# A change to a kernel

A Trainium2 kernel in raw Bass. Each change is traced through the code before it is run; then its result is given, and at the end why.

## The inputs

From the reference program:

~~~python
D_MODEL = 2048
BATCH = 1
SEQ = 256
DEPTH = 1
CHUNK = 64
Q_BLOCK = 128
HEAD_DIM = 128
FOX_HEADS = 6
FOX_W = FOX_HEADS * HEAD_DIM
DIFF_HEADS = 4
DIFF_DIM = 64
DIFF_VDIM = 2 * DIFF_DIM
DIFF_QK_W = DIFF_HEADS * 2 * DIFF_DIM
DIFF_W = DIFF_HEADS * DIFF_VDIM
SWA_HEADS = 6
SWA_KV_HEADS = 2
SWA_REP = SWA_HEADS // SWA_KV_HEADS
SWA_W = SWA_HEADS * HEAD_DIM
SWA_KV_W = SWA_KV_HEADS * HEAD_DIM
SWA_WINDOW = 128
WINDOW_CHUNKS = SWA_WINDOW // CHUNK
REL_BUCKETS = 32
REL_MAX_DIST = 128
REL_HEADS = DIFF_HEADS + SWA_HEADS
D_FF = -(-8 * D_MODEL // (3 * 256)) * 256
N_BRANCH = 3
EPS = 1e-6
NEG = -1e30
SPLIT_SIZES = [FOX_W, FOX_W, FOX_W, FOX_HEADS,
               DIFF_QK_W, DIFF_QK_W, DIFF_W,
               SWA_W, SWA_KV_W, SWA_KV_W]
IN_W = sum(SPLIT_SIZES)
SPLIT_POINTS = [int(v) for v in np.cumsum(SPLIT_SIZES)[:-1]]
kernel_name = "hybrid_gated_fox_diff_swa_block"
_drawn_inputs = setup_inputs
def setup_inputs(seed: int = 0) -> dict:
    key = jax.random.key(seed)
    ks = jax.random.split(key, 24)
    def nrm(k, shape, scale):
        return jax.random.normal(k, shape, jnp.float32) * scale
    L, D = DEPTH, D_MODEL
    return {
        "x": nrm(ks[0], (BATCH, SEQ, D), 1.0),
        "w_in": nrm(ks[1], (L, D, IN_W), D ** -0.5),
        "b_forget": 2.0 + nrm(ks[2], (L, FOX_HEADS), 0.5),
        "lambda_q1": nrm(ks[3], (L, DIFF_DIM), 0.1),
        "lambda_k1": nrm(ks[4], (L, DIFF_DIM), 0.1),
        "lambda_q2": nrm(ks[5], (L, DIFF_DIM), 0.1),
        "lambda_k2": nrm(ks[6], (L, DIFF_DIM), 0.1),
        "diff_subln_g": 1.0 + nrm(ks[7], (L, DIFF_VDIM), 0.02),
        "swa_sinks": nrm(ks[8], (L, SWA_HEADS), 0.5),
        "rel_bias_table": nrm(ks[9], (REL_BUCKETS, REL_HEADS), 0.5),
        "w_branch_fox": nrm(ks[10], (L, FOX_W, D), FOX_W ** -0.5),
        "w_branch_diff": nrm(ks[11], (L, DIFF_W, D), DIFF_W ** -0.5),
        "w_branch_swa": nrm(ks[12], (L, SWA_W, D), SWA_W ** -0.5),
        "w_gate": nrm(ks[13], (L, D, N_BRANCH * D), D ** -0.5),
        "b_gate": nrm(ks[14], (L, N_BRANCH * D), 0.02),
        "w_out": nrm(ks[15], (L, D, D), D ** -0.5),
        "norm_mix_g": 1.0 + nrm(ks[16], (L, D), 0.02),
        "norm_ffn_g": 1.0 + nrm(ks[17], (L, D), 0.02),
        "w_ffn_gate": nrm(ks[18], (L, D, D_FF), D ** -0.5),
        "w_ffn_up": nrm(ks[19], (L, D, D_FF), D ** -0.5),
        "w_ffn_down": nrm(ks[20], (L, D_FF, D), D_FF ** -0.5),
        "norm_final_g": 1.0 + nrm(ks[21], (D,), 0.02),
    }
def setup_inputs(seed=0):
    import zlib
    import numpy as np
    out = dict(_drawn_inputs(seed))
    spreads = {}
    factors = {'lambda_q1': 4.603,
     'lambda_k1': 3.342,
     'lambda_q2': 64.0,
     'diff_subln_g': 6.039,
     'swa_sinks': 64.0,
     'b_gate': 8.0,
     'norm_mix_g': 3.323,
     'norm_ffn_g': 4.182,
     'norm_final_g': 7.631}
    for name, (base, spread) in spreads.items():
        noise = np.random.default_rng([zlib.crc32(name.encode()), seed]).standard_normal(out[name].shape)
        drawn = base * np.exp(spread * noise) if base else spread * noise
        out[name] = __import__('jax').numpy.asarray(drawn.astype(out[name].dtype))
    for name, factor in factors.items():
        out[name] = (out[name] * factor).astype(out[name].dtype)
    return out
~~~

## The kernel

This version passes the check below. Parts that the changes do not touch are left out, as marked.

~~~python
from contextlib import ExitStack
import numpy as np
import concourse.bass as bass
from concourse import mybir
F32 = mybir.dt.float32
F32R = mybir.dt.float32r
ALU = mybir.AluOpType
ACT = mybir.ActivationFunctionType
AX = mybir.AxisListType
P = 128
SEQ = 256
HALVES = SEQ // P
D = 2048
EPS = 1e-6
NEG = -1e30
HD = 128
FOX, DIFF, SWA, SWA_KV = 6, 4, 6, 2
FOX_Q, FOX_K, FOX_V, FOX_F = 0, FOX * HD, 2 * FOX * HD, 3 * FOX * HD
DIFF_Q = FOX_F + FOX
DIFF_K, DIFF_V = DIFF_Q + DIFF * HD, DIFF_Q + 2 * DIFF * HD
SWA_Q = DIFF_Q + 3 * DIFF * HD
SWA_K = SWA_Q + SWA * HD
SWA_V = SWA_K + SWA_KV * HD
IN_W = SWA_V + SWA_KV * HD
LAM_INIT = 0.8 - 0.6 * 1.0
CHUNK = 64
BUCKETS, MAX_DIST = 32, 128
REL_HEADS = DIFF + SWA
RELS = 3 * P - 1
PWS = [DIFF_Q // 5] * 6 + [470] * 4
PWS += [IN_W - sum(PWS)]
PB = len(PWS)
PCOL = [sum(PWS[:b]) for b in range(PB)]
REST = IN_W - DIFF_Q
CB = 512
NCB = D // CB
BRANCHES = 3
D_FF = 5632
FB = D_FF // CB
GATE_PAIR, BRANCH_PAIR = (0, 1, 0), (1, 0, 1)
PROJ_PAIR, INPUT_PAIR = (1, 0), (1, 0, 2, 3)
KT = D // P
BU = KT // 2
U_GATE = PB * BU
GATE_UNITS = (BRANCHES + 1) * BU
U_OUT = U_GATE + NCB * GATE_UNITS
U_FFN = U_OUT + NCB * BU
FFN_UNITS = 3 * BU
U_FFN1 = U_FFN + 2 * BU
U_TAIL = U_FFN1 + (FB - 1) * FFN_UNITS
UNITS = U_TAIL + BU
RING = 4
RAW = 4
BRANCH_K = (FOX, DIFF, SWA)
BRANCH_UNITS = [(b, k) for b in range(BRANCHES) for k in range(0, BRANCH_K[b], 2)]
TURN_M = NCB
TURN_X = 2 * NCB
TURN_A = 3 * NCB
NITEMS = FOX + DIFF + SWA
NMAPS = FOX + 2 * DIFF + SWA
STEP_AT = [47, 50, 53, 56, 59, 62, 74, 77, 80, 83, 90, 92, 95, 97, 99, 102, 104, 107]
BIAS_AT, FORGET_AT = 40, 40
class At:
    def __init__(self, i, j=None, stride=0):
        self.i, self.j, self.stride = i, j, stride
    def plus(self, k):
        return At(self.i + k, self.j, self.stride)
    def count(self, per=1, times=1, plus=0):
        base = times * (self.i // per) + plus
        return base if self.j is None else self.j * (times * self.stride // per) + base
class Lin:
    def __init__(self, base, j=None, step=0):
        self.base, self.j, self.step = base, j, step
    def plus(self, k):
        v = self.base + k
        return v if self.j is None else self.j * self.step + v
def attention_items():
    items, m = [], 0
# ... lines 79 to 89 left out
def build(nc, x_d, w_in, b_forget, lq1, lk1, lq2, lk2, subln_g, sinks, rel_table, w_fox, w_diff, w_swa,
          w_gate, b_gate, w_out, mix_g, ffn_g, w_fg, w_fu, w_fd, final_g, consts, onehot, out_d):
    scratch = nc.dram_tensor("rel_rows", (REL_HEADS, RELS), F32, kind="Internal").ap()
    items = attention_items()
    with ExitStack() as ctx:
        def sb(name, shape, dt=F32, where=ctx):
            return where.enter_context(nc.sbuf_tensor(name, shape, dt))
        def sem(name):
            return ctx.enter_context(nc.semaphore(name))
# ... lines 99 to 103 left out
        raw = sb("raw", [P, RAW, 4, CB])
        w_hi = sb("w_hi", [P, RING, 2, CB], F32R)
        w_lo = sb("w_lo", [P, RING, 2, CB], F32R)
        ident = sb("ident", [P, P])
# ... lines 108 to 114 left out
        with ExitStack() as late:
            gate = sb("gate", [P, BRANCHES, HALVES, CB], where=late)
            gbias = sb("gbias", [P, BRANCHES, CB], where=late)
            sb("spare", [P, HALVES * DIFF_Q - 3 * BRANCHES * CB], where=late)
            mT_hi = sb("mT_hi", [P, KT, SEQ], F32R, where=late)
            mT_lo = sb("mT_lo", [P, KT, SEQ], F32R, where=late)
            merged = sb("merged", [P, HALVES, CB], where=late)
        with ExitStack() as last:
            silu = sb("silu", [P, HALVES, CB], where=last)
            hidden = sb("hidden", [P, HALVES, CB], where=last)
            sq_junk = sb("sq_junk", [P, 2, CB], where=last)
            fin_g = sb("fin_g", [P, D], where=last)
        x = xbuf[:, :].rearrange("p (h d) -> p h d", h=HALVES)
        def proj(h, c, n=P):
            if isinstance(c, int) and c >= DIFF_Q:
                return proj_rest[:, h, c - DIFF_Q:c - DIFF_Q + n]
            return proj_fox[:, h, bass.ds(c, n)]
        anti = cst[:, 0:128]
        neg_tri = cst[:, 128:640].rearrange("p (t q) -> p t q", t=2)
        mask_fox, mask_diff, mask_swa = (cst[:, 640 + 256 * i:896 + 256 * i] for i in range(3))
        btf = bt[:, :, :].rearrange("p h k -> p (h k)")
        oh = btf[0:BUCKETS, 0:RELS]
        rows = btf[0:REL_HEADS, 384:384 + RELS]
# ... lines 138 to 147 left out
        def cols(n):
            used[0] += n
            return stat[:, used[0] - n:used[0]]
# ... lines 151 to 160 left out
        acc = [[ctx.enter_context(nc.psum_tensor(f"acc{p}{h}", [P, CB], F32)) for h in range(HALVES)]
               for p in range(4)]
        x_landed = [sem(f"x_landed{n}") for n in range(NCB)]
        x_again = sem("x_again")
        ident_landed = sem("ident_landed")
        small_landed = sem("small_landed")
        prep_landed = sem("prep_landed")
        gains_turned, gains_ready = sem("gains_turned"), sem("gains_ready")
        rows_ready, rows_stored, flipped_landed = sem("rows_ready"), sem("rows_stored"), sem("flipped_landed")
        raw_landed = [sem(f"raw_landed{i}") for i in range(RAW)]
        bias_landed = [sem(f"bias_landed{b}") for b in range(BRANCHES)]
        hi_ready, lo_ready, unit_used = sem("hi_ready"), sem("lo_ready"), sem("unit_used")
        turned, turned_hi, turned_lo = sem("turned"), sem("turned_hi"), sem("turned_lo")
        proj_act, proj_dve = sem("proj_act"), sem("proj_dve")
        squared, var_ready, root_ready, rstd_ready = (sem(n) for n in ("squared", "var_ready", "root_ready", "rstd_ready"))
        vec_made, bt_turned, bt_ready = sem("vec_made"), sem("bt_turned"), sem("bt_ready")
        z_saved, gate_ready, branch_read, merge_step, m_ready = (
            sem(n) for n in ("z_saved", "gate_ready", "branch_read", "merge_step", "m_ready"))
        x_added, silu_ready, hidden_ready = (
            sem(n) for n in ("x_added", "silu_ready", "hidden_ready"))
        out_ready, out_stored, fin_landed = sem("out_ready"), sem("out_stored"), sem("fin_landed")
        dve_step, act_step = sem("dve_step"), sem("act_step")
        lam_dots, lam_exps, zf_ready, ez_ready, logf_ready, negc_made, negc_ready = (
            sem(n) for n in ("lam_dots", "lam_exps", "zf_ready", "ez_ready", "logf_ready", "negc_made", "negc_ready"))
        at_T, at_Tev, at_S, at_max, at_exp, at_norm, at_PT, at_PTev, at_PV, at_hi, at_lo = (
            sem(n) for n in ("at_T", "at_Tev", "at_S", "at_max", "at_exp", "at_norm", "at_PT", "at_PTev",
# ... lines 187 to 189 left out
        block = ctx.enter_context(nc.Block())
        def k_tiles(w):
            return w[0, :, :].rearrange("(t p) n -> p t n", p=P)
        @block.sync
        def _(sp):
            xv = x_d[0, :, :].rearrange("(h p) d -> p h d", p=P)
            def chunk(u, w, k, cols_, width=CB, part=None):
                slot = (u.i // 2) % RAW
                if u.i // 2 >= RAW and not (part and part[0]):
                    sp.wait_ge(lo_ready, u.count(plus=2 - 2 * RAW))
                first, tiles = part or (0, 4)
                sp.dma_start(raw[:, slot, first:first + tiles, 0:width], k_tiles(w)[:, k:k + tiles, cols_])\
                    .then_inc(raw_landed[slot], 32 * tiles // 4)
            def load_proj(u, col, width):
                for c in range(4):
                    chunk(u.plus(2 * c), w_in, 4 * c, bass.ds(col, width), width)
            for n in range(NCB):
                sp.dma_start(x[:, :, n * CB:(n + 1) * CB], xv[:, :, n * CB:(n + 1) * CB]).then_inc(x_landed[n], 16)
                if n in (0, 3):
                    chunk(At(n // 3 * 2), w_in, n // 3 * 4, bass.ds(0, PWS[0]), PWS[0])
            for c in (2, 3):
                chunk(At(2 * c), w_in, 4 * c, bass.ds(0, PWS[0]), PWS[0])
            with sp.Fori(0, 5) as j:
                load_proj(At(BU, j, BU), j * PWS[0] + PWS[0], PWS[0])
            with sp.Fori(0, 4) as j:
                load_proj(At(6 * BU, j, BU), j * PWS[6] + PCOL[6], PWS[6])
            load_proj(At(10 * BU), PCOL[10], PWS[10])
            def load_gates(u, n, first):
                for b in range(BRANCHES):
                    for c in range(4):
                        chunk(u.plus(BU * b + 2 * c), w_gate, 4 * c, bass.ds(n * CB + b * D, CB))
                    if not first:
                        sp.wait_ge(z_saved, Lin(2 * (b + 1) - 2 * BRANCHES, n, 2 * BRANCHES).plus(0))
                    elif b == 0:
                        sp.wait_ge(at_lo, FOX)
                    bg = b_gate[0:1, bass.ds(n * CB + b * D, CB)].broadcast_to([P, CB])
                    sp.dma_start(gbias[:, b, :], bg).then_inc(bias_landed[b], 16)
                tiles = [(w, k) for w, kt in zip((w_fox, w_diff, w_swa), BRANCH_K) for k in range(0, kt, 2)]
                for c in range(4):
# ... lines 229 to 235 left out
            load_gates(At(U_GATE), 0, True)
            sp.wait_ge(at_lo, NITEMS)
            for n in range(NCB):
                sp.dma_start(x[:, :, n * CB:(n + 1) * CB], xv[:, :, n * CB:(n + 1) * CB]).then_inc(x_again, 16)
            with sp.Fori(1, NCB) as n:
                load_gates(At(U_GATE, n, GATE_UNITS), n, False)
# ... lines 242 to 247 left out
            def load_down(u, f):
                for c in range(NCB):
                    slot = (u.i // 2 + c) % RAW
                    sp.wait_ge(lo_ready, u.count(plus=2 * c + 2 - 2 * RAW))
                    src = w_fd[0, bass.ds(f * CB, CB), :].rearrange("(t p) n -> p t n", p=P)
                    sp.dma_start(raw[:, slot, :, :], src[:, :, c * CB:(c + 1) * CB]).then_inc(raw_landed[slot], 32)
            load_ffn(At(U_FFN), w_fg, 0)
            load_ffn(At(U_FFN + BU), w_fu, 0)
# ... lines 256 to 263 left out
            for n in range(NCB):
                sp.wait_ge(out_ready, HALVES * (n + 1))
                sp.dma_start(ov[:, :, n * CB:(n + 1) * CB], x[:, :, n * CB:(n + 1) * CB]).then_inc(out_stored, 16)
            sp.wait_ge(out_stored, 16 * NCB)
        @block.gpsimd
        def _(pool):
            with nc.allow_non_contiguous_dma(reason="a gain with channels on partitions"):
                pool.dma_start(sub_g, subln_g[0, :].rearrange("(p a) -> p a", a=1)).then_inc(small_landed, 16)
            pool.dma_start(oh, onehot).then_inc(prep_landed, 16)
            pool.dma_start(tab, rel_table).then_inc(prep_landed, 16)
            pool.dma_start(cst[:, :], consts[:, P:P + 1408]).then_inc(small_landed, 16)
            pool.dma_start(bforget, b_forget.broadcast_to([P, FOX])).then_inc(small_landed, 16)
            pool.dma_start(sink_c, sinks.broadcast_to([P, SWA])).then_inc(small_landed, 16)
            for i, v in enumerate((lq1, lk1, lq2, lk2)):
                pool.dma_start(lamv[:, i, :], v.broadcast_to([P, 64])).then_inc(small_landed, 16)
            pool.wait_ge(rows_ready, 1)
            pool.dma_start(scratch, rows).then_inc(rows_stored, 16)
            pool.wait_ge(rows_stored, 16)
            pool.wait_ge(turned, 2 * NCB)
            pool.wait_ge(squared, HALVES * NCB)
            pool.dma_start(flipped.rearrange("p (h k) -> p h k", h=REL_HEADS),
                           bass.AP(scratch.tensor, 0, [[1, P], [RELS, REL_HEADS], [1, SEQ]])).then_inc(flipped_landed, 16)
        SMALL = 16 * 8
        @block.tensor
        def _(pe):
            def unit(u, pair, xh, xl, kts, first, last_, width=CB, at_kt=None):
                s = u.i % RING
                pe.wait_ge(hi_ready, u.count(plus=1))
# ... lines 292 to 302 left out
            def turn(src, pair):
                for kt in range(4):
# ... lines 305 to 308 left out
                    if kt % 2:
                        mm.then_inc(turned, 1)
            pe.wait_ge(ident_landed, 48)
            nc.tensor.transpose(acc[3][1][:, 0:2 * KT], gain_rows, ident[0:2 * KT, 0:2 * KT]).then_inc(gains_turned, 1)
            for n in range(NCB):
                pe.wait_ge(x_landed[n], 16)
                if n == 3:
                    pe.wait_ge(gains_ready, 1)
                turn(x[:, :, n * CB:(n + 1) * CB], INPUT_PAIR[n])
            def proj_block(u, pair, width, at_unit=None, first=False):
                if not first:
                    pe.wait_ge(hi_ready, u.count(plus=1 - RING))
                    pe.wait_ge(lo_ready, u.count(plus=1 - RING))
                for i in range(BU):
                    if first:
                        pe.wait_ge(turned_lo, max(i + 1, 2))
                    unit(u.plus(i), pair, hT_hi, hT_lo, (2 * i, 2 * i + 1), i == 0, i == BU - 1, width)
                    if at_unit:
                        at_unit(u.i + i)
# ... lines 328 to 340 left out
            def scores(k, i):
                kind, head, _, _, _, _, maps = items[k]
                m, t, o = maps[i], qkT[k % 2], acc[2][1]
                pe.wait_ge(at_Tev, k + 1)
                if m:
                    pe.wait_ge(at_max, m)
                else:
                    pe.wait_ge(negc_ready, 1)
                r = slice(64 * i, 64 * i + 64) if kind == "diff" else slice(0, P)
                fox = kind == "fox"
                nc.tensor.matmul(o[:, 0:P], t[r, 0:P], t[r, SEQ:SEQ + P], start=True, stop=not fox)
                if fox:
                    l0 = lf[:, 0, head:head + 1].broadcast_to([P, P])
                    l1 = lf[:, 1, head:head + 1].broadcast_to([P, P])
                    nc.tensor.matmul(o[:, 0:P], l0, neg_tri[:, 0, 0:P], start=False, stop=True)
                mm = nc.tensor.matmul(o[:, P:3 * P], t[r, P:2 * P], t[r, SEQ:2 * SEQ], start=True, stop=not fox)
                if fox:
                    nc.tensor.matmul(o[:, P:3 * P], l0, neg_tri[:, 0, :], start=False, stop=False)
                    mm = nc.tensor.matmul(o[:, 2 * P:3 * P], l1, neg_tri[:, 1, P:2 * P], start=False, stop=True)
                mm.then_inc(at_S, 1)
            def part_a(s):
                if 0 <= s - 3 < NITEMS and items[s - 3][0] == "diff":
                    k = s - 3
                    pe.wait_ge(y_ready, k - FOX + 1)
                    pe.wait_ge(at_PTev, k + 2)
                    for h in range(HALVES):
                        mm = nc.tensor.transpose(acc[3][0][:, h * P:(h + 1) * P], ytok[k % 2][:, h * P:(h + 1) * P],
                                                 ident[:, :])
                    mm.then_inc(y_turned, 1)
                if s < NITEMS:
                    _, _, qc, kc, _, _, _ = items[s]
                    if s:
                        pe.wait_ge(at_Tev, s)
                    saved = {"fox": 5, "diff": 9, "swa": PB}[items[s][0]]
                    pe.wait_ge(proj_act, saved)
                    pe.wait_ge(proj_dve, saved)
                    for i, c in enumerate((qc, kc)):
                        for h in range(HALVES):
                            at = i * SEQ + h * P
                            mm = nc.tensor.transpose(acc[2][0][:, at:at + P], proj(h, c), ident[:, :])
                    mm.then_inc(at_T, 1)
                if 0 <= s - 1 < NITEMS and len(items[s - 1][6]) == 2:
                    scores(s - 1, 1)
                if 0 <= s - 2 < NITEMS:
                    k = s - 2
                    kind, _, _, _, vc, _, _ = items[k]
                    pe.wait_ge(at_PTev, k + 1)
                    if k and items[k - 1][0] == "diff":
                        pe.wait_ge(y_ready, k - FOX)
                    elif k:
                        pe.wait_ge(at_lo, k)
                    o, t = acc[3][1], pT[k % 2]
                    v0, v1 = proj(0, vc), proj(1, vc)
                    if kind == "diff":
                        nc.tensor.matmul(o[:, 0:P], t[:, 0:P], v0, start=True, stop=True)
                        nc.tensor.matmul(o[:, P:2 * P], t[:, P:2 * P], v0, start=True, stop=False)
                        mm = nc.tensor.matmul(o[:, P:2 * P], t[:, 2 * P:3 * P], v1, start=False, stop=True)
                    else:
                        nc.tensor.matmul(o[:, 0:2 * P], v0, t[:, 0:2 * P], start=True, stop=False)
                        mm = nc.tensor.matmul(o[:, P:2 * P], v1, t[:, 2 * P:3 * P], start=False, stop=True)
                    mm.then_inc(at_PV, 1)
            def part_b(s):
                if s < NITEMS:
                    scores(s, 0)
                if 0 <= s - 1 < NITEMS:
                    k = s - 1
                    pe.wait_ge(at_norm, k + 1)
                    if k:
                        pe.wait_ge(at_PTev, k)
                    if k >= 2 and items[k - 2][0] == "diff":
                        pe.wait_ge(at_lo, k - 1)
                    p = sc[k % 2][0]
                    for i in range(3):
                        mm = nc.tensor.transpose(acc[3][0][:, i * P:(i + 1) * P], p[:, i * P:(i + 1) * P], ident[:, :])
                    mm.then_inc(at_PT, 1)
            def attention(u):
                if u == BIAS_AT:
                    pe.wait_ge(flipped_landed, 16)
                    pe.wait_ge(small_landed, SMALL)
                    flip_bias(range(4))
                if u == BIAS_AT + 3:
                    pe.wait_ge(bt_ready, 4)
                    flip_bias((4,))
                if u == FORGET_AT + 5:
                    forget_sums()
                if u in STEP_AT:
                    part_a(STEP_AT.index(u))
                if u - 1 in STEP_AT:
                    part_b(STEP_AT.index(u - 1))
            proj_block(At(0), PROJ_PAIR[0], PWS[0], first=True)
            pe.wait_ge(prep_landed, 32)
            nc.tensor.matmul(acc[2][0][0:REL_HEADS, 0:RELS], tab, oh, start=True, stop=True).then_inc(vec_made, 1)
            with pe.Fori(0, 2) as j:
                proj_block(At(BU, j, 2 * BU), PROJ_PAIR[1], PWS[0])
                proj_block(At(2 * BU, j, 2 * BU), PROJ_PAIR[0], PWS[0])
            for b in range(5, PB):
                proj_block(At(b * BU), PROJ_PAIR[b % 2], PWS[b], attention)
            def gates(u, n, first):
                nth = Lin(0, n, 2 * BRANCHES) if not first else Lin(0)
                for b in range(BRANCHES):
                    if first and b < 2:
                        pe.wait_ge(proj_act, PB - 1 + b)
                        pe.wait_ge(proj_dve, PB - 1 + b)
                    elif b < 2:
                        pe.wait_ge(branch_read, nth.plus(2 * (b + 2) - 2 * BRANCHES))
                    else:
                        pe.wait_ge(z_saved, nth.plus(2))
                    for i in range(BU):
                        unit(u.plus(b * BU + i), GATE_PAIR[b], hT_hi, hT_lo, (2 * i, 2 * i + 1), i == 0, i == BU - 1)
                        if b == 0 and i == 1 and not first:
                            pe.wait_ge(m_ready, Lin(0, n, 2).plus(0))
                            pe.wait_ge(turned_lo, Lin(2 * TURN_M - 2, n, 2).plus(0))
                            turn(merged, 3)
                        if first:
                            attention(u.i + b * BU + i)
                for i, (b, k) in enumerate(BRANCH_UNITS):
                    if k == 0:
                        if b == 2:
                            pe.wait_ge(branch_read, nth.plus(2))
                        else:
                            pe.wait_ge(z_saved, nth.plus(2 * (b + 2)))
                        base = sum(BRANCH_K[:b])
                        if first:
                            pe.wait_ge(at_lo, (FOX, FOX + DIFF, NITEMS)[b])
                    unit(u.plus(BRANCHES * BU + i), BRANCH_PAIR[b], yT_hi, yT_lo, (base + k, base + k + 1), k == 0,
                         k + 2 == BRANCH_K[b])
            gates(At(U_GATE), 0, True)
            with pe.Fori(1, NCB) as n:
                gates(At(U_GATE, n, GATE_UNITS), n, False)
            for n in range(NCB):
                if n < 2:
                    pe.wait_ge(branch_read, 2 * BRANCHES * NCB)
                else:
                    pe.wait_ge(x_added, HALVES * (n - 1))
                for i in range(BU):
                    if n == 0 and i in (0, 6):
                        pe.wait_ge(turned_lo, 2 * TURN_X - (2 if i == 0 else 0))
                    unit(At(U_OUT + n * BU + i), n % 2, mT_hi, mT_lo, (2 * i, 2 * i + 1), i == 0, i == BU - 1)
                    if i == 1 and n == 0:
                        pe.wait_ge(m_ready, 2 * NCB)
                        turn(merged, 3)
                    elif i == 1:
                        pe.wait_ge(x_added, HALVES * n)
                        pe.wait_ge(turned_lo, 2 * (TURN_X + n - 1))
                        turn(x[:, :, (n - 1) * CB:n * CB], 3)
            def down(u, added):
                for c, pair in enumerate((2, 1, 2, 3)):
                    if c == 2:
                        pe.wait_ge(x_added, added.plus(2))
                    for i in range(2):
                        unit(u.plus(2 * c + i), pair, yT_hi, yT_lo, (2 * i, 2 * i + 1), i == 0, i == 1)
# ... lines 492 to 521 left out
                down(u.plus(BU), added)
                pe.wait_ge(x_added, added.plus(4))
                up_or_gate(u.plus(2 * BU), 1)
            added = Lin(HALVES * NCB * FB)
            turn_hidden(2 * FB, added)
            pe.wait_ge(turned_lo, 2 * TURN_A + 2 * FB)
            down(At(U_TAIL), added)
        @block.scalar
        def _(act):
            def split(u, width=CB):
                s, r = u.i % RING, (u.i // 2) % RAW
                if u.i % 2 == 0:
                    act.wait_ge(raw_landed[r], u.count(2 * RAW, 32, 32))
                if u.i >= RING:
                    act.wait_ge(unit_used, u.count(plus=1 - RING))
                half = 2 * (u.i % 2)
                nc.scalar.activation(w_hi[:, s, :, 0:width], raw[:, r, half:half + 2, 0:width], ACT.Copy)\
                    .then_inc(hi_ready, 1)
            def turn_hi(seen, pair, dst, gain=None):
                for b in range(2):
                    act.wait_ge(turned, seen.plus(b + 1))
                    if gain is None:
                        op = nc.scalar.activation(dst(2 * b, 2), acc[pair][b][:, :].rearrange("p (k t) -> p k t", k=2),
                                                  ACT.Copy)
                    else:
                        for k in range(2):
                            op = nc.scalar.activation(dst(2 * b + k, 1)[:, 0, :], acc[pair][b][:, k * SEQ:(k + 1) * SEQ],
                                                      ACT.Copy, scale=gain(2 * b + k))
                    op.then_inc(turned_hi, 1)
            def hT_at(n):
                return lambda kt, m: hT_hi[:, 4 * n + kt:4 * n + kt + m, :]
            def gain(row, n):
                return lambda kt: gcol[:, row, 4 * n + kt:4 * n + kt + 1]
            def square(k, n):
                for h in range(HALVES):
                    if k or h:
                        act.wait_ge(squared, HALVES * k + h)
                    nc.scalar.activation(squares_to[h], x[:, h, n * CB:(n + 1) * CB], ACT.Square,
                                         accum_out=ss[:, h * NCB + n:h * NCB + n + 1]).then_inc(squared, 1)
            def root(k):
                act.wait_ge(var_ready, k + 1)
                nc.scalar.activation(lnv, var, ACT.Ln).then_inc(act_step, 1)
                steps[0] += 1
                act.wait_ge(act_step, steps[0])
                nc.scalar.activation(rst, lnv, ACT.Exp, scale=-0.5).then_inc(root_ready, 1)
            act.dma_start(ident[:, :], consts[:, 0:P]).then_inc(ident_landed, 16)
            for i, g in enumerate((mix_g, ffn_g)):
                act.dma_start(gain_rows[i * KT:(i + 1) * KT, :], g[0, :].rearrange("(t p) -> t p", p=P))\
                    .then_inc(ident_landed, 16)
            act.preload_act_table_set("natural_log_exp_and_others")
            steps = [0]
            squares_to = [proj(h, IN_W - CB, CB) for h in range(HALVES)]
            act.wait_ge(gains_ready, 1)
            for n in range(NCB):
                turn_hi(Lin(2 * n), INPUT_PAIR[n], hT_at(n), gain(0, n))
                if n < 2:
                    split(At(2 * n), PWS[0])
                    split(At(2 * n + 1), PWS[0])
            def first_block(i):
                if i < NCB:
                    square(i, i)
                if i == 6:
                    act.wait_ge(lam_dots, 2)
                    nc.scalar.activation(lame, lam2, ACT.Exp).then_inc(lam_exps, 1)
                    root(0)
            def proj_ticks(u, col, width, then=None, after=None):
                for i in range(BU):
                    split(u.plus(i + RING), (width, then or width)[i // 4])
                    if after:
                        after(u.i + i)
                act.wait_ge(unit_used, u.count(plus=BU))
                act.wait_ge(rstd_ready, 1)
                nc.scalar.activation(proj(0, col, width), acc[PROJ_PAIR[(u.i // BU) % 2]][0][:, 0:width], ACT.Copy,
                                     scale=rst[:, 0:1]).then_inc(proj_act, 1)
            def forget_logs():
                act.wait_ge(zf_ready, 1)
                nc.scalar.activation(absz, zf, ACT.Abs).then_inc(act_step, 1)
                act.wait_ge(act_step, steps[0] + 1)
                nc.scalar.activation(ez, absz, ACT.Exp, scale=-1.0).then_inc(act_step, 1)
                act.wait_ge(act_step, steps[0] + 2)
                nc.scalar.activation(absz, ez, ACT.Ln, bias=1.0).then_inc(ez_ready, 1)
                steps[0] += 2
            def exps(k, i):
                kind, head, _, _, _, _, maps = items[k]
                m, t = maps[i], sc[k % 2][i]
                act.wait_ge(at_max, m + 1)
                for h, (a, b) in enumerate(((0, P), (P, 3 * P))):
                    op = nc.scalar.activation(t[:, a:b], t[:, a:b], ACT.Exp, bias=nmax[:, 2 * m + h:2 * m + h + 1],
                                              accum_out=sums[:, 2 * m + h:2 * m + h + 1])
                if kind == "swa":
                    op = nc.scalar.activation(sink_e[:, 2 * head:2 * head + 2], nmax[:, 2 * m:2 * m + 2], ACT.Exp,
                                              bias=sink_c[:, head:head + 1])
                op.then_inc(at_exp, 1)
            def part_a(s):
                if 0 <= s - 3 < NITEMS and items[s - 3][0] == "diff":
                    act.wait_ge(y_turned, s - 3 - FOX + 1)
                    nc.scalar.activation(yT_hi[:, items[s - 3][5], :], acc[3][0][:, 0:SEQ], ACT.Copy,
                                         scale=sub_g).then_inc(at_hi, 1)
                if s < NITEMS:
                    kind = items[s][0]
                    act.wait_ge(at_T, s + 1)
                    if s == 0:
                        act.wait_ge(bt_ready, 5)
                    if s >= 2:
                        act.wait_ge(at_S, items[s - 2][6][-1] + 1)
                    scale = float((HD // 2 if kind == "diff" else HD) ** -0.5)
                    nc.scalar.activation(qkT[s % 2][:, 0:SEQ], acc[2][0][:, 0:SEQ], ACT.Copy, scale=scale)
                    nc.scalar.activation(qkT[s % 2][:, SEQ:], acc[2][0][:, SEQ:], ACT.Copy).then_inc(at_Tev, 1)
                if 0 <= s - 1 < NITEMS and len(items[s - 1][6]) == 2:
                    exps(s - 1, 1)
                if 0 <= s - 2 < NITEMS:
                    k = s - 2
                    act.wait_ge(at_PV, k + 1)
                    o = acc[3][1]
                    if items[k][0] == "diff":
                        for h in range(HALVES):
                            if k > FOX or h:
                                act.wait_ge(y_squared, 2 * (k - FOX) + h)
                            nc.scalar.activation(junk_a, o[:, h * P:(h + 1) * P], ACT.Square, accum_out=ysq[:, h:h + 1])\
                                .then_inc(y_squared, 1)
                    else:
                        nc.scalar.activation(yT_hi[:, items[k][5], :], o[:, 0:SEQ], ACT.Copy).then_inc(at_hi, 1)
            def part_b(s):
                if 0 <= s - 2 < NITEMS and items[s - 2][0] == "diff":
                    act.wait_ge(y_var, s - 2 - FOX + 1)
                    nc.scalar.activation(yln, yvar, ACT.Ln).then_inc(act_step, 1)
                    steps[0] += 1
                    act.wait_ge(act_step, steps[0])
                    nc.scalar.activation(yr, yln, ACT.Exp, scale=-0.5).then_inc(y_root, 1)
                if 0 <= s - 1 < NITEMS:
                    k = s - 1
                    act.wait_ge(at_PT, k + 1)
                    if k >= 2:
                        act.wait_ge(at_PV, k - 1)
                    nc.scalar.activation(pT[k % 2], acc[3][0][:, 0:3 * P], ACT.Copy).then_inc(at_PTev, 1)
                if s < NITEMS:
                    exps(s, 0)
            def attention(u):
                if u == FORGET_AT + 1:
                    forget_logs()
                if u in STEP_AT:
                    part_a(STEP_AT.index(u))
                if u - 1 in STEP_AT:
                    part_b(STEP_AT.index(u - 1))
            proj_ticks(At(0), 0, PWS[0], after=first_block)
            with act.Fori(0, 2) as j:
                proj_ticks(At(BU, j, 2 * BU), j * (2 * PWS[0]) + PWS[0], PWS[0])
                proj_ticks(At(2 * BU, j, 2 * BU), j * (2 * PWS[0]) + 2 * PWS[0], PWS[0])
            for b in range(5, PB):
                proj_ticks(At(b * BU), PCOL[b], PWS[b], (PWS + [CB])[b + 1], attention)
            def gate_ticks(u, n, first):
                nth = Lin(0) if first else Lin(0, n, 2 * BRANCHES)
                for i in range(GATE_UNITS):
                    split(u.plus(i + RING))
                    if first:
                        attention(u.i + i)
                    if i == 2 and not first:
                        turn_hi(Lin(2 * TURN_M - 2, n, 2), 3, lambda kt, m: mT_hi[:, bass.ds(4 * n - 4 + kt, m), :])
                    if i % BU == BU - 1 and i < BRANCHES * BU:
                        b = i // BU
                        act.wait_ge(z_saved, nth.plus(2 * (b + 1)))
                        nc.scalar.activation(gate[:, b, :, :], gate[:, b, :, :], ACT.Sigmoid).then_inc(gate_ready, 1)
            gate_ticks(At(U_GATE), 0, True)
            with act.Fori(1, NCB) as n:
                gate_ticks(At(U_GATE, n, GATE_UNITS), n, False)
            squares_to = [sq_junk[:, h, :] for h in range(HALVES)]
            for n in range(NCB):
                for i in range(BU):
                    split(At(U_OUT + n * BU + i + RING))
                    if i == 2 and n == 0:
                        turn_hi(Lin(2 * TURN_X - 2), 3, lambda kt, m: mT_hi[:, 4 * NCB - 4 + kt:4 * NCB - 4 + kt + m, :])
                    elif i == 2:
                        turn_hi(Lin(2 * (TURN_X + n - 1)), 3, hT_at(n - 1), gain(1, n - 1))
            def ffn_ticks(u, body, first, f):
                for i in range(body):
                    split(u.plus(i + RING))
                    if i == 2 and first:
                        turn_hi(Lin(2 * TURN_A - 2), 3, hT_at(NCB - 1), gain(1, NCB - 1))
# ... lines 700 to 728 left out
        def _(dve):
            steps = [0]
            def link(op):
                steps[0] += 1
                op.then_inc(dve_step, 1)
                dve.wait_ge(dve_step, steps[0])
            def split(u, width=CB):
                s, r = u.i % RING, (u.i // 2) % RAW
                half = 2 * (u.i % 2)
                dve.wait_ge(hi_ready, u.count(plus=1))
                nc.vector.tensor_tensor(w_lo[:, s, :, 0:width], raw[:, r, half:half + 2, 0:width],
                                        w_hi[:, s, :, 0:width].bitcast(F32), ALU.subtract).then_inc(lo_ready, 1)
            def turn_lo(seen, pair, dst, hi, gain=None):
                for b in range(2):
# ... lines 743 to 753 left out
            def at_of(t, n):
                return lambda kt, m: t[:, 4 * n + kt:4 * n + kt + m, :]
            def gain(row, n):
                return lambda kt: gcol[:, row, 4 * n + kt:4 * n + kt + 1]
# ... lines 758 to 778 left out
            def first_block(i):
                if i == 5:
                    dve.wait_ge(small_landed, SMALL)
                    link(nc.vector.tensor_tensor(lamv[:, 0, :], lamv[:, 0, :], lamv[:, 1, :], ALU.mult))
                    link(nc.vector.tensor_tensor(lamv[:, 2, :], lamv[:, 2, :], lamv[:, 3, :], ALU.mult))
                    nc.vector.reduce_sum(lam2[:, 0:1], lamv[:, 0, :], AX.X).then_inc(lam_dots, 1)
                    nc.vector.reduce_sum(lam2[:, 1:2], lamv[:, 2, :], AX.X).then_inc(lam_dots, 1)
                    variance(0)
                if i == 7:
                    dve.wait_ge(lam_exps, 1)
                    link(nc.vector.tensor_tensor(neglam, lame[:, 1:2], lame[:, 0:1], ALU.subtract))
                    link(nc.vector.tensor_scalar(neglam, neglam, -LAM_INIT, None, ALU.add))
                    link(nc.vector.tensor_scalar(sub_g, sub_g, 1.0 - LAM_INIT, None, ALU.mult))
                    rstd(0)
            def proj_ticks(u, col, width, then=None, after=None):
                for i in range(BU):
                    split(u.plus(i + RING), (width, then or width)[i // 4])
                    if after:
                        after(u.i + i)
                dve.wait_ge(unit_used, u.count(plus=BU))
                dve.wait_ge(rstd_ready, 1)
                nc.vector.tensor_scalar(proj(1, col, width), acc[PROJ_PAIR[(u.i // BU) % 2]][1][:, 0:width],
                                        rst[:, 1:2], None, ALU.mult).then_inc(proj_dve, 1)
# ... lines 802 to 817 left out
            def forget_logs():
                dve.wait_ge(ez_ready, 1)
                link(nc.vector.tensor_scalar(zf, zf, 0.0, None, ALU.min))
                nc.vector.tensor_tensor(logf, zf, absz, ALU.subtract).then_inc(logf_ready, 1)
# ... lines 822 to 874 left out
                op.then_inc(at_norm, 1)
                dve.wait_ge(at_norm, k + 1)
            def part_a(s):
                if 0 <= s - 3 < NITEMS and items[s - 3][0] == "diff":
                    k = s - 3
                    dve.wait_ge(at_hi, k + 1)
                    nc.vector.scalar_tensor_tensor(out=yT_lo[:, items[k][5], :], in0=acc[3][0][:, 0:SEQ], scalar=sub_g,
                                                   in1=yT_hi[:, items[k][5], :].bitcast(F32), op0=ALU.mult,
                                                   op1=ALU.subtract).then_inc(at_lo, 1)
                if 0 <= s - 1 < NITEMS and len(items[s - 1][6]) == 2:
                    maxima(s - 1, 1)
                if 0 <= s - 1 < NITEMS:
                    normed(s - 1)
                if 0 <= s - 2 < NITEMS:
                    k = s - 2
                    if items[k][0] == "diff":
                        dve.wait_ge(y_squared, 2 * (k - FOX) + 2)
                        nc.vector.tensor_scalar(yvar, ysq, 1.0 / HD, EPS, ALU.mult, ALU.add).then_inc(y_var, 1)
                    else:
                        dve.wait_ge(at_hi, k + 1)
                        nc.vector.tensor_tensor(yT_lo[:, items[k][5], :], acc[3][1][:, 0:SEQ],
                                                yT_hi[:, items[k][5], :].bitcast(F32), ALU.subtract).then_inc(at_lo, 1)
            def part_b(s):
                if s < NITEMS:
                    maxima(s, 0)
                if 0 <= s - 2 < NITEMS and items[s - 2][0] == "diff":
                    k = s - 2
                    dve.wait_ge(y_root, k - FOX + 1)
                    link(newton(yr, yvar, yt))
                    for h in range(HALVES):
                        op = nc.vector.tensor_scalar(ytok[k % 2][:, h * P:(h + 1) * P], acc[3][1][:, h * P:(h + 1) * P],
                                                     yr[:, h:h + 1], None, ALU.mult)
                    op.then_inc(y_ready, 1)
            def attention(u):
                if u == BIAS_AT + 1:
                    bias_masks(range(4))
                if u == BIAS_AT + 4:
                    bias_masks((4,))
                if u == FORGET_AT:
                    forget_inputs()
                if u == FORGET_AT + 2:
                    forget_logs()
                if u == FORGET_AT + 6:
                    forget_sums()
                if u in STEP_AT:
                    part_a(STEP_AT.index(u))
                if u - 1 in STEP_AT:
                    part_b(STEP_AT.index(u - 1))
# ... lines 923 to 930 left out
            def gate_ticks(u, n, first):
                nth = Lin(0) if first else Lin(0, n, 2 * BRANCHES)
                step4 = Lin(0) if first else Lin(0, n, 4)
                nth3 = Lin(0) if first else Lin(0, n, BRANCHES)
                for i in range(GATE_UNITS):
                    split(u.plus(i + RING))
                    if first:
                        attention(u.i + i)
                    if i == 2 and not first:
                        turn_lo(Lin(2 * TURN_M - 2, n, 2), 3, lambda kt, m: mT_lo[:, bass.ds(4 * n - 4 + kt, m), :],
                                lambda kt, m: mT_hi[:, bass.ds(4 * n - 4 + kt, m), :])
                    if i % BU == BU - 1 and i < BRANCHES * BU:
                        b = i // BU
                        dve.wait_ge(unit_used, u.count(plus=i + 1))
                        dve.wait_ge(bias_landed[b], 16 if first else n * 16 + 16)
                        for h in range(HALVES):
                            nc.vector.scalar_tensor_tensor(out=gate[:, b, h, :], in0=acc[GATE_PAIR[b]][h][:, :], scalar=rst[:, h:h + 1],
                                                           in1=gbias[:, b, :], op0=ALU.mult, op1=ALU.add)\
                                .then_inc(z_saved, 1)
                    at = i - BRANCHES * BU
                    if at >= 0 and BRANCH_UNITS[at][1] + 2 == BRANCH_K[BRANCH_UNITS[at][0]]:
                        b = BRANCH_UNITS[at][0]
                        dve.wait_ge(unit_used, u.count(plus=i + 1))
                        dve.wait_ge(gate_ready, nth3.plus(b + 1))
                        for h in range(HALVES):
                            dst = merged[:, h, :] if b == 0 else gate[:, b, h, :]
                            nc.vector.tensor_tensor(dst, acc[BRANCH_PAIR[b]][h][:, :], gate[:, b, h, :], ALU.mult)\
                                .then_inc(branch_read, 1)
                        if b:
                            for h in range(HALVES):
                                dve.wait_ge(branch_read, nth.plus(2 * b + h + 1))
                                if b == 2:
                                    dve.wait_ge(merge_step, Lin(0, step4.j, 2).plus(h + 1))
                                nc.vector.tensor_tensor(merged[:, h, :], merged[:, h, :], gate[:, b, h, :], ALU.add)\
                                    .then_inc(merge_step if b == 1 else m_ready, 1)
                dve.wait_ge(m_ready, Lin(2, step4.j, 2).plus(0))
# ... lines 967 to 1029 left out
_INS = ["x", "w_in", "b_forget", "lambda_q1", "lambda_k1", "lambda_q2", "lambda_k2", "diff_subln_g", "swa_sinks",
# ... lines 1031 to 1035 left out
    ident = np.eye(P, dtype=np.float32)
# ... lines 1037 to 1042 left out
    consts = np.concatenate([ident, anti, tri, fox, diff, swa], axis=1).astype(np.float32)
# ... lines 1044 to 1051 left out
def kernel(**inputs):
# ... lines 1053 to 1060 left out
    for name, a in data:
        arrays[f"in_{name}_dram"] = a
        args.append(nc.dram_tensor(f"in_{name}_dram", a.shape, _mybir.dt.from_np(a.dtype), kind="ExternalInput").ap())
    args.append(nc.dram_tensor("out_0_dram", (1, SEQ, D), F32, kind="ExternalOutput").ap())
# ... lines 1065 to 1068 left out
~~~

## The check

Each version is built for the chip and then run in the instruction-level simulator with its race detector on. The run must end, and the outputs must be finite and agree with the reference within bounds. A version can fail by a data race, a semaphore race, a deadlock, NaN or inf, wrong values, a read of memory that it has not written, or a refusal by the build. The simulator fills memory that was never written with NaN and refuses most reads of bytes that still belong to an earlier tile.

## Change 1, to the kernel above

~~~diff
--- before.py
+++ after.py
@@ -58,7 +58,7 @@
 TURN_A = 3 * NCB
 NITEMS = FOX + DIFF + SWA
 NMAPS = FOX + 2 * DIFF + SWA
-STEP_AT = [47, 50, 53, 56, 59, 62, 74, 77, 80, 83, 90, 92, 95, 97, 99, 102, 104, 107]
+STEP_AT = [47, 50, 53, 56, 59, 62, 74, 77, 80, 83, 90, 93, 96, 99, 102, 105, 108, 111]
 BIAS_AT, FORGET_AT = 40, 40
 class At:
     def __init__(self, i, j=None, stride=0):
@@ -125,6 +125,8 @@
             sq_junk = sb("sq_junk", [P, 2, CB], where=last)
             fin_g = sb("fin_g", [P, D], where=last)
         x = xbuf[:, :].rearrange("p (h d) -> p h d", h=HALVES)
+        def two_maps(k):
+            return 0 <= k < NITEMS and len(items[k][6]) == 2
         def proj(h, c, n=P):
             if isinstance(c, int) and c >= DIFF_Q:
                 return proj_rest[:, h, c - DIFF_Q:c - DIFF_Q + n]
@@ -203,10 +205,14 @@
             def load_proj(u, col, width):
                 for c in range(4):
                     chunk(u.plus(2 * c), w_in, 4 * c, bass.ds(col, width), width)
+            sp.dma_start(ident[:, :], consts[:, 0:P]).then_inc(ident_landed, 16)
             for n in range(NCB):
                 sp.dma_start(x[:, :, n * CB:(n + 1) * CB], xv[:, :, n * CB:(n + 1) * CB]).then_inc(x_landed[n], 16)
-                if n in (0, 3):
-                    chunk(At(n // 3 * 2), w_in, n // 3 * 4, bass.ds(0, PWS[0]), PWS[0])
+                if n == 0:
+                    for part in ((0, 2), (2, 2)):
+                        chunk(At(0), w_in, part[0], bass.ds(0, PWS[0]), PWS[0], part)
+                if n == 3:
+                    chunk(At(2), w_in, 4, bass.ds(0, PWS[0]), PWS[0])
             for c in (2, 3):
                 chunk(At(2 * c), w_in, 4 * c, bass.ds(0, PWS[0]), PWS[0])
             with sp.Fori(0, 5) as j:
@@ -379,7 +385,7 @@
                             at = i * SEQ + h * P
                             mm = nc.tensor.transpose(acc[2][0][:, at:at + P], proj(h, c), ident[:, :])
                     mm.then_inc(at_T, 1)
-                if 0 <= s - 1 < NITEMS and len(items[s - 1][6]) == 2:
+                if two_maps(s - 1):
                     scores(s - 1, 1)
                 if 0 <= s - 2 < NITEMS:
                     k = s - 2
@@ -402,8 +408,10 @@
             def part_b(s):
                 if s < NITEMS:
                     scores(s, 0)
-                if 0 <= s - 1 < NITEMS:
-                    k = s - 1
+                if not two_maps(s - 1):
+                    turn_probabilities(s - 1)
+            def turn_probabilities(k):
+                if 0 <= k < NITEMS:
                     pe.wait_ge(at_norm, k + 1)
                     if k:
                         pe.wait_ge(at_PTev, k)
@@ -427,6 +435,8 @@
                     part_a(STEP_AT.index(u))
                 if u - 1 in STEP_AT:
                     part_b(STEP_AT.index(u - 1))
+                if u - 2 in STEP_AT and two_maps(STEP_AT.index(u - 2) - 1):
+                    turn_probabilities(STEP_AT.index(u - 2) - 1)
             proj_block(At(0), PROJ_PAIR[0], PWS[0], first=True)
             pe.wait_ge(prep_landed, 32)
             nc.tensor.matmul(acc[2][0][0:REL_HEADS, 0:RELS], tab, oh, start=True, stop=True).then_inc(vec_made, 1)
@@ -469,7 +479,7 @@
                 gates(At(U_GATE, n, GATE_UNITS), n, False)
             for n in range(NCB):
                 if n < 2:
-                    pe.wait_ge(branch_read, 2 * BRANCHES * NCB)
+                    pe.wait_ge(branch_read, 2 * BRANCHES * (NCB - 1) + (4, 6)[n])
                 else:
                     pe.wait_ge(x_added, HALVES * (n - 1))
                 for i in range(BU):
@@ -528,9 +538,11 @@
             down(At(U_TAIL), added)
         @block.scalar
         def _(act):
-            def split(u, width=CB):
+            def split(u, width=CB, halves=False):
                 s, r = u.i % RING, (u.i // 2) % RAW
-                if u.i % 2 == 0:
+                if halves:
+                    act.wait_ge(raw_landed[r], 16 + 16 * (u.i % 2))
+                elif u.i % 2 == 0:
                     act.wait_ge(raw_landed[r], u.count(2 * RAW, 32, 32))
                 if u.i >= RING:
                     act.wait_ge(unit_used, u.count(plus=1 - RING))
@@ -564,7 +576,6 @@
                 steps[0] += 1
                 act.wait_ge(act_step, steps[0])
                 nc.scalar.activation(rst, lnv, ACT.Exp, scale=-0.5).then_inc(root_ready, 1)
-            act.dma_start(ident[:, :], consts[:, 0:P]).then_inc(ident_landed, 16)
             for i, g in enumerate((mix_g, ffn_g)):
                 act.dma_start(gain_rows[i * KT:(i + 1) * KT, :], g[0, :].rearrange("(t p) -> t p", p=P))\
                     .then_inc(ident_landed, 16)
@@ -575,8 +586,8 @@
             for n in range(NCB):
                 turn_hi(Lin(2 * n), INPUT_PAIR[n], hT_at(n), gain(0, n))
                 if n < 2:
-                    split(At(2 * n), PWS[0])
-                    split(At(2 * n + 1), PWS[0])
+                    split(At(2 * n), PWS[0], halves=n == 0)
+                    split(At(2 * n + 1), PWS[0], halves=n == 0)
             def first_block(i):
                 if i < NCB:
                     square(i, i)
@@ -627,7 +638,7 @@
                     scale = float((HD // 2 if kind == "diff" else HD) ** -0.5)
                     nc.scalar.activation(qkT[s % 2][:, 0:SEQ], acc[2][0][:, 0:SEQ], ACT.Copy, scale=scale)
                     nc.scalar.activation(qkT[s % 2][:, SEQ:], acc[2][0][:, SEQ:], ACT.Copy).then_inc(at_Tev, 1)
-                if 0 <= s - 1 < NITEMS and len(items[s - 1][6]) == 2:
+                if two_maps(s - 1):
                     exps(s - 1, 1)
                 if 0 <= s - 2 < NITEMS:
                     k = s - 2
@@ -648,14 +659,16 @@
                     steps[0] += 1
                     act.wait_ge(act_step, steps[0])
                     nc.scalar.activation(yr, yln, ACT.Exp, scale=-0.5).then_inc(y_root, 1)
-                if 0 <= s - 1 < NITEMS:
-                    k = s - 1
+                if not two_maps(s - 1):
+                    save_probabilities(s - 1)
+                if s < NITEMS:
+                    exps(s, 0)
+            def save_probabilities(k):
+                if 0 <= k < NITEMS:
                     act.wait_ge(at_PT, k + 1)
                     if k >= 2:
                         act.wait_ge(at_PV, k - 1)
                     nc.scalar.activation(pT[k % 2], acc[3][0][:, 0:3 * P], ACT.Copy).then_inc(at_PTev, 1)
-                if s < NITEMS:
-                    exps(s, 0)
             def attention(u):
                 if u == FORGET_AT + 1:
                     forget_logs()
@@ -663,6 +676,8 @@
                     part_a(STEP_AT.index(u))
                 if u - 1 in STEP_AT:
                     part_b(STEP_AT.index(u - 1))
+                if u - 2 in STEP_AT and two_maps(STEP_AT.index(u - 2) - 1):
+                    save_probabilities(STEP_AT.index(u - 2) - 1)
             proj_ticks(At(0), 0, PWS[0], after=first_block)
             with act.Fori(0, 2) as j:
                 proj_ticks(At(BU, j, 2 * BU), j * (2 * PWS[0]) + PWS[0], PWS[0])
@@ -679,8 +694,9 @@
                         turn_hi(Lin(2 * TURN_M - 2, n, 2), 3, lambda kt, m: mT_hi[:, bass.ds(4 * n - 4 + kt, m), :])
                     if i % BU == BU - 1 and i < BRANCHES * BU:
                         b = i // BU
-                        act.wait_ge(z_saved, nth.plus(2 * (b + 1)))
-                        nc.scalar.activation(gate[:, b, :, :], gate[:, b, :, :], ACT.Sigmoid).then_inc(gate_ready, 1)
+                        for g in (range(BRANCHES) if b == BRANCHES - 1 else ()) if first else (b,):
+                            act.wait_ge(z_saved, nth.plus(2 * (g + 1)))
+                            nc.scalar.activation(gate[:, g, :, :], gate[:, g, :, :], ACT.Sigmoid).then_inc(gate_ready, 1)
             gate_ticks(At(U_GATE), 0, True)
             with act.Fori(1, NCB) as n:
                 gate_ticks(At(U_GATE, n, GATE_UNITS), n, False)
@@ -881,7 +897,7 @@
                     nc.vector.scalar_tensor_tensor(out=yT_lo[:, items[k][5], :], in0=acc[3][0][:, 0:SEQ], scalar=sub_g,
                                                    in1=yT_hi[:, items[k][5], :].bitcast(F32), op0=ALU.mult,
                                                    op1=ALU.subtract).then_inc(at_lo, 1)
-                if 0 <= s - 1 < NITEMS and len(items[s - 1][6]) == 2:
+                if two_maps(s - 1):
                     maxima(s - 1, 1)
                 if 0 <= s - 1 < NITEMS:
                     normed(s - 1)
~~~

### Trace

1. Hunks in order.
 - `STEP_AT`: the last seven steps move, ending at 111.
 - `two_maps(k)`: a new predicate over `items`.
 - SP queue: the `ident` load moves there, and the first weight chunk (slot 0 of `raw`, `raw_landed[0]`) becomes two DMAs.
 - PE: `two_maps` replaces a condition, and for two-map items the probability transposes (`acc[3][0]`, `at_PT`) move to `u - 2`.
 - PE output stage: the `branch_read` threshold becomes 22 or 24.
 - ACT `split`: gains `halves`, with new `raw_landed` thresholds.
 - ACT: the `ident` DMA is removed, and units 0 and 1 use `halves`.
 - ACT: `save_probabilities` (`pT`, `at_PTev`) is split off and deferred for two-map items.
 - ACT: the first pass's sigmoids (`gate`, `z_saved`, `gate_ready`) are gathered at the third gate.
 - DVE: `two_maps` in `part_a`.

2. `STEP_AT`. `U_GATE` is 11*8 = 88. PE calls `attention(u.i + b * BU + i)` for units 88..111 only. Step 17 sits at 111, so its `part_b` would need u = 112, which PE never reaches. Is work lost? `part_b(17)` has s < 16 false and k = 16 outside `NITEMS` = 16, so it is empty. `part_b(16)` falls at 109 and turns item 15. `part_a(17)` at 111 does the PV of item 15. Nothing is lost.

3. Does the later finish deadlock the first gates? At i = 23 ACT does `split(115)`, which waits `unit_used` 112, met once unit 111 is done. PE finishes unit 111 and then issues PV 15, whose `at_PTev` 16 was given by ACT at u = 109. ACT then gives `at_hi` 16 and DVE gives `at_lo` 16. SP, which waits `at_lo` for `NITEMS`, has by then issued every chunk of units 88..119: its last wait, for unit 118, is 118 + 2 - 8 = 112, already met. PE's waits `at_lo` 6, 10 and 16 come after unit 111. No cycle. Of `gate` over the old fox projections: fox item 5 had its PV at step 7, unit 77, well before the first write at unit 95. `load_gates` is partly left out; its printed `at_lo` FOX wait is unaffected.

4. `two_maps`. It closes over `items`, assigned earlier in `build`; for k = -1 or 16 it is False, and `turn_probabilities` and `save_probabilities` bound k themselves. The inner functions are defined before `attention` is called. Closed.

5. Deferred transposes. Diff items are k = 6..9, so s = 7..10 at 77, 80, 83, 90. The deferred calls fall at 79, 82, 85, 92, each before the next step (80, 83, 90, 93). On PE the order is still scores(s, 0), then turn of s-1, then `part_a(s+1)`; only a unit comes between. On ACT exps(s, 0) now precedes the save of s-1. Middle trip s = 8: exps(8, 0) waits `at_max`, from DVE's maxima(8, 0), from `at_S` of scores(8, 0), issued by PE at 81. That chain, as printed, does not need `at_PTev` of item 7. `maxima` is left out, so any extra wait there is not judged.

6. Bank `acc[3][0]`. Turn of k waits `at_PTev` k, and for k-2 diff also `at_lo` k-1. For k = 8 at 85, `at_lo` 7 is given by DVE `part_a(9)` at 83, after `at_hi` 7. The y transpose in `part_a(10)` waits `at_PTev` 9, given by ACT at 85. `pT[k % 2]` is guarded by `at_PV` k-1, and PV waits `at_PTev` k+1. The waits travelled with the code.

7. `ident` on SP. The only printed wait is PE's `pe.wait_ge(ident_landed, 48)`: 16 from SP plus 2*16 from ACT. The threshold is the whole sum, so which DMA ends first does not matter.

8. The split chunk. For part (0, 2): slot 0, `u.i // 2` = 0, no wait, destination `raw[:, 0, 0:2, 0:PWS[0]]`, source tiles 0..1, increment 32*2//4 = 16. For part (2, 2): `raw[:, 0, 2:4]`, tiles 2..3, increment 16 on the same `raw_landed[0]`. Addresses are right. SP issues them back to back with no wait between.

9. Their consumer. `split(At(0), PWS[0], halves=n == 0)` does `act.wait_ge(raw_landed[r], 16 + 16 * (u.i % 2))`: unit 0 waits for 16, unit 1 for 32. Unit 0 then reads `raw[:, 0, 0:2]`. Is the count 16 proof that the first DMA has landed? Both DMAs are in flight on one semaphore, and together they will bring 32. The Trainium skill's DMA page states that a DMA's increment arrives as +1 per engine as each finishes, that completion is not FIFO per issuing queue, and that with two DMAs sharing a semaphore the lower threshold can be passed by the later DMA's early increments. It names one semaphore per in-flight slot as the rule. Here 16 can be reached by the second part alone, or by a mix of both.

10. Could another wait close it? ACT first runs `turn_hi` for n = 0, which waits `gains_ready` and `turned` up to 2, hence on `ident_landed` and `x_landed[0]`. None of these covers the w_in DMAs. SP issues x chunk 0 before the parts, so its landing says nothing of them. DVE's `split` waits `hi_ready`, downstream of the same wait. Nothing orders the second part's increment after the wait for 16. The old code had one DMA with increment 32 and a wait for 32. From the second use of slot 0 (unit 8) the count is 64 and `u.count(2 * RAW, 32, 32)` gives 64, so only unit 0's wait is affected.

11. `branch_read`. Per n, DVE adds 2 after each of three branches. The last pass ends at 24, and branch 1 at 18 + 4 = 22. `BRANCH_PAIR` = (1, 0, 1): pair 0 is last read by branch 1, so output block n = 0 into pair 0 may start at 22; block 1 into pair 1 waits 24. The last transposed `merged` is still awaited through `m_ready` 8. Closed.

12. Sigmoids. At i = 23 ACT waits `z_saved` 2, 4, 6; DVE reaches 6 at i = 23 after its attention step, which needs only ACT's earlier `at_hi`. `gate_ready` reaches 3 before DVE's first use at i = 26. Later passes take `(b,)`.

13. Weighing. Layout, bank and deadlock questions close. One fault remains: ACT's wait for 16 on `raw_landed[0]` can be met by increments of either of two unordered DMAs. The pattern is present on every schedule, at the very first weight unit, whether or not stale bytes are then read. The expected report is a semaphore race on that wait; a data race on `raw` is the same fault seen from the memory side. The residual doubt is whether the detector treats two DMAs of one queue as ordered.

Verdict before the run: it fails with a semaphore race (chance of passing: 9 in 100).

### Result

The version failed with a semaphore race.

~~~text
SemaphoreRace: Activation (I-4331) waits for semaphore $113 raw_landed0 >= 16, which can be met by SP (I-54) (incremented it to 16) and also by SP (I-55) (incremented it to 32): on hardware the wait may pass after either.
~~~

## Trying a fix

Step 9 found this fault: Activation's I-4331 is unit 0's wait for 16 on `raw_landed0` ($113). SP's I-54 and I-55 are the two half-chunk DMAs. The first half needs its own semaphore, while `raw_landed[0]` must still total 32 for later thresholds.

~~~diff
--- before.py
+++ after.py
@@ -171,4 +171,5 @@
         rows_ready, rows_stored, flipped_landed = sem("rows_ready"), sem("rows_stored"), sem("flipped_landed")
         raw_landed = [sem(f"raw_landed{i}") for i in range(RAW)]
+        half_landed = sem("half_landed")
         bias_landed = [sem(f"bias_landed{b}") for b in range(BRANCHES)]
         hi_ready, lo_ready, unit_used = sem("hi_ready"), sem("lo_ready"), sem("unit_used")
@@ -196,5 +197,5 @@
         def _(sp):
             xv = x_d[0, :, :].rearrange("(h p) d -> p h d", p=P)
-            def chunk(u, w, k, cols_, width=CB, part=None):
+            def chunk(u, w, k, cols_, width=CB, part=None, signal=None):
                 slot = (u.i // 2) % RAW
                 if u.i // 2 >= RAW and not (part and part[0]):
@@ -202,5 +203,5 @@
                 first, tiles = part or (0, 4)
                 sp.dma_start(raw[:, slot, first:first + tiles, 0:width], k_tiles(w)[:, k:k + tiles, cols_])\
-                    .then_inc(raw_landed[slot], 32 * tiles // 4)
+                    .then_inc(*(signal or (raw_landed[slot], 32 * tiles // 4)))
             def load_proj(u, col, width):
                 for c in range(4):
@@ -210,6 +211,6 @@
                 sp.dma_start(x[:, :, n * CB:(n + 1) * CB], xv[:, :, n * CB:(n + 1) * CB]).then_inc(x_landed[n], 16)
                 if n == 0:
-                    for part in ((0, 2), (2, 2)):
-                        chunk(At(0), w_in, part[0], bass.ds(0, PWS[0]), PWS[0], part)
+                    for part, signal in (((0, 2), (half_landed, 16)), ((2, 2), (raw_landed[0], 32))):
+                        chunk(At(0), w_in, part[0], bass.ds(0, PWS[0]), PWS[0], part, signal)
                 if n == 3:
                     chunk(At(2), w_in, 4, bass.ds(0, PWS[0]), PWS[0])
@@ -542,5 +543,5 @@
                 s, r = u.i % RING, (u.i // 2) % RAW
                 if halves:
-                    act.wait_ge(raw_landed[r], 16 + 16 * (u.i % 2))
+                    act.wait_ge(raw_landed[r] if u.i % 2 else half_landed, 16 + 16 * (u.i % 2))
                 elif u.i % 2 == 0:
                     act.wait_ge(raw_landed[r], u.count(2 * RAW, 32, 32))
~~~

Unit 0 waits for 16 on `half_landed`, which only the first DMA raises; unit 1 waits for 32 on `raw_landed[0]`, which only the second has raised by then. The next chunk in slot 0 waits for `lo_ready` 2, so unit 8 still finds 64. One semaphore is added. The remaining risk is a second fault that the early race hid, in the deferred transposes or the 22 on `branch_read`; the printed waits appear to cover both. Chance of passing: 86 in 100.

The patched version passed the check.

The pass confirms that unit 0's wait is no longer flagged and that no second fault was hidden behind it in the simulator; the patched version was not run on a chip. The patch cures the fault: each half is awaited on the count that its own DMA raises. It costs one semaphore and gives up no overlap and no part of the change. No other printed wait counts only a part of what several DMAs in flight together bring. The other hunks passed together, so none is proven alone.

## Why change 1 failed

The deciding rule is on the Trainium skill's DMA page: each SDMA engine posts its own +1, and two DMAs in flight on one semaphore can pass a lower threshold on increments of the later one. Before change 1, one DMA brought the whole first chunk and a single wait asked for its full count.

A chip could read stale data: the same page reports stale partitions observed on trn2 in one test program with this pattern. This kernel on a chip: not run.

The trace in hindsight. The forecast before the run of change 1 was right. Steps 9 and 10 decided it, and both hold.

Recounted: 115 + 1 - 4 = 112, 118 + 2 - 8 = 112, `branch_read` 18 + 4 = 22, and deferred turns at 79, 82, 85 and 92.

The result settles the doubt in step 13: the checker does not take the increments of these two DMAs to come in the order in which the one queue issued them. The patched version keeps the step, transpose, `branch_read` and sigmoid edits, so the closures in steps 2 to 6, 11 and 12 met no objection in the simulator. Steps 3 and 5 leaned partly on the left-out parts of `load_gates` and `maxima`, and said so.

To carry over. For a wait for at least a count, check that each increment it does not count is ordered after the wait or after the increments that it counts. The issue order of two DMAs on one queue gives neither, so a wait for the first part's share alone is open to the second part when one DMA is split into two on one semaphore.
